# A change to a kernel

A Trainium2 kernel in Tile for eight cores. Each change is traced through the code before it is run; then its result is given, and at the end why.

## The inputs

From the reference program:

~~~python
D_MODEL = 2048
BATCH = 1
SEQ = 256
DEPTH = 1
DIFF_HEADS = 8
DIFF_QK_DIM = 64
DIFF_V_DIM = 2 * DIFF_QK_DIM
DIFF_DIM = DIFF_HEADS * DIFF_V_DIM
Q_BLOCK = 128
RWKV_HEADS = 16
RWKV_HEAD_DIM = 64
RWKV_DIM = RWKV_HEADS * RWKV_HEAD_DIM
DECAY_LORA = 64
AAA_LORA = 64
GATE_LORA = 160
RWKV_IN = 3 * RWKV_DIM + 2 * DECAY_LORA + 2 * AAA_LORA + GATE_LORA
N_MEM = 256
MEM_HEADS = 4
MEM_HEAD_DIM = 256
MEM_DIM = MEM_HEADS * MEM_HEAD_DIM
N_BRANCH = 3
BRANCH_DIM = 1024
D_FF = 5632
CONV_WIDTH = 3
N_IN = 3 * DIFF_DIM + RWKV_IN + MEM_DIM + N_BRANCH * D_MODEL
NORM_EPS = 1e-6
LNX_EPS = 64e-5
kernel_name = "hybrid_diffattn_rwkv7_memxattn_convglu_encoder"
_first_inputs = setup_float32
_narrow_inputs = setup_float32
~~~

The reference program's inputs, by name, type and shape, before any split over the cores:

~~~text
x: bfloat16 [1, 256, 2048]
mem: bfloat16 [1, 256, 2048]
attn_norm_g: bfloat16 [1, 2048]
w_in: bfloat16 [1, 2048, 13728]
diff_qk_g: bfloat16 [1, 2, 2, 64]
diff_lambda: bfloat16 [1, 4, 64]
diff_subln_g: bfloat16 [1, 128]
rwkv_mu: bfloat16 [1, 2, 3488]
rwkv_w0: bfloat16 [1, 2, 1024]
rwkv_w2: bfloat16 [1, 2, 64, 1024]
rwkv_a0: bfloat16 [1, 2, 1024]
rwkv_a2: bfloat16 [1, 2, 64, 1024]
rwkv_g2: bfloat16 [1, 160, 1024]
rwkv_k_k: bfloat16 [1, 1024]
rwkv_k_a: bfloat16 [1, 1024]
rwkv_r_k: bfloat16 [1, 16, 64]
rwkv_lnx_g: bfloat16 [1, 1024]
rwkv_lnx_b: bfloat16 [1, 1024]
mem_norm_g: bfloat16 [1, 2048]
w_mem_kv: bfloat16 [1, 2048, 2048]
mem_qk_g: bfloat16 [1, 2, 256]
w_branch: bfloat16 [1, 3, 1024, 2048]
w_out: bfloat16 [1, 2048, 2048]
ffn_norm_g: bfloat16 [1, 2048]
w_ffn_up: bfloat16 [1, 2048, 11264]
ffn_conv_w: bfloat16 [1, 3, 5632]
ffn_conv_b: bfloat16 [1, 5632]
w_ffn_down: bfloat16 [1, 5632, 2048]
~~~

## The kernel

This version passes the check below. Parts that the changes do not touch are left out, as marked.

~~~python
import numpy as np
import ml_dtypes
from concourse import mybir, bass
BF = mybir.dt.bfloat16
F32 = mybir.dt.float32
AF = mybir.ActivationFunctionType
OP = mybir.AluOpType
AX = mybir.AxisListType
ALL8 = ("core_a", "core_b", "hbm")
GROUPS = [list(range(8))]
DECAY = float(np.exp(-0.5))
def input_shard_spec():
    return {
        "rwkv_w0": (None, None, ALL8),
        "rwkv_w2": (None, None, None, ALL8),
        "rwkv_a0": (None, None, ALL8),
        "rwkv_a2": (None, None, None, ALL8),
        "rwkv_g2": (None, None, ALL8),
        "rwkv_k_k": (None, ALL8),
        "rwkv_k_a": (None, ALL8),
        "rwkv_r_k": (None, ALL8, None),
        "rwkv_lnx_g": (None, ALL8),
# ... lines 23 to 29 left out
def _consts():
# ... lines 31 to 51 left out
    cols["ma16"] = cols["ma"] * np.tile(b16, (1, 2))
# ... lines 53 to 55 left out
    cols["scan"] = np.tile(np.concatenate([(tt % 64 != 0), (tt % 64 != 63)])[None], (128, 1)).astype(float)
# ... lines 57 to 62 left out
def kernel(tc, ins, outs):
# ... lines 64 to 76 left out
    ENG = mybir.EngineType
    es = contextlib.ExitStack()
    with es:
# ... lines 80 to 82 left out
        def w4(shape, name, dt=BF):
            return wp.tile(shape, dt, tag="w4", bufs=11, name=name)
        def w8(shape, name, dt=BF):
            return wp.tile(shape, dt, tag="w8", bufs=9, name=name)
        def T(shape, name, dt=BF):
            return kp.tile(shape, dt, name=name)
        def E1(shape, name, dt=BF):
            return kp.tile(shape, dt, tag="e1", bufs=7, name=name)
        def E2(shape, name, dt=BF):
            return kp.tile(shape, dt, tag="e2", bufs=6, name=name)
        def scr(shape, name, dt=F32, bufs=4):
            return kp.tile(shape, dt, tag="scr", bufs=bufs, name=name)
        def t8(nm):
            return kp.tile([128, 8, 64], BF, tag="t1", bufs=17, name=nm)
        def ps(tag, shape, name, dt=F32):
            return pp.tile(shape, dt, tag=tag, bufs={"pj": 2, "at": 2, "rw": 4}[tag], name=name)
        def lora_off(pid):
            o = pid * 64 - ((pid + 2) // 8) * 32 - ((pid + 1) // 8) * 64
            return o.with_bounds(min_val=0, max_val=352)
        hist = []
        def wdma(o, i, after=None):
            ins_ = nc.sync.dma_start(out=o, in_=i)
            if after is not None:
                tc.add_manual_dep(
# ... lines 107 to 111 left out
            if len(hist) >= 3:
                tc.add_manual_dep(
# ... lines 114 to 119 left out
        def wsplit(o, i, n=2):
            k = o.shape[1]
            st = k // n
            for q in range(n):
                wdma(o[:, q * st : (q + 1) * st], i[:, q * st : (q + 1) * st])
        V, S, G, TE = nc.vector, nc.scalar, nc.gpsimd, nc.tensor
# ... lines 126 to 128 left out
        def C(n, lo=0, hi=None):
            o, w = coff[n]
            return cb[:, o + lo : o + (w if hi is None else hi)]
# ... lines 132 to 154 left out
        cnt = {"A": 8, "B": 0, "C": 0}
        def prow(name, grp, srcs, eng=None):
            t_ = {"A": rA, "B": rB, "C": rC}[grp]
            pcol[name] = (grp, cnt[grp])
            for src in srcs:
                n_, w_ = src.shape
                (eng or G).dma_start(out=t_[cnt[grp] : cnt[grp] + n_, 0:w_], in_=src)
                cnt[grp] += n_
        wl = w4([128, 16, 64], "w_lora")
        wdma(wl[:], win[:, :, bass.ds(lora_off(pid_s) + 6144, 64)])
        wr = {}
        def wload(nm, src, w=128):
            wr[nm] = (w4 if w == 128 else w8)([128, 16, w], "w_" + nm)
            wsplit(wr[nm], src)
        def wcol(c0):
            return win[:, :, bass.ds(pid_s * 128 + c0, 128)]
# ... lines 171 to 198 left out
        def PCV(a_, i):
            o_ = (2 + 5 * a_ + i if i < 5 else 17 + a_) if a_ < 3 else 20 + i
            return pfC[:, o_ : o_ + 1]
# ... lines 202 to 228 left out
        ident = C("ident")
        I32 = mybir.dt.int32
        def newton(ss, n, scale, eps, nm, tok=None):
            v = T([128, n], nm + "_v", F32)
            y_ = T([128, n], nm + "_y", F32)
            t_ = T([128, n], nm + "_t", F32)
            if tok is None:
                V.tensor_scalar(v[:], ss, scale, eps, op0=OP.mult, op1=OP.add if eps > 1e-20 else OP.max)
            else:
                V.scalar_tensor_tensor(v[:], ss, scale, tok[0], op0=OP.mult, op1=OP.mult)
                V.tensor_scalar(v[:], v[:], eps, None, op0=OP.add)
            V.tensor_scalar(
# ... lines 241 to 243 left out
            for _ in range(2):
                V.tensor_tensor(t_[:], y_[:], y_[:], op=OP.mult)
                V.scalar_tensor_tensor(t_[:], t_[:], -0.5, v[:], op0=OP.mult, op1=OP.mult)
                V.scalar_tensor_tensor(y_[:], t_[:], 1.5, y_[:], op0=OP.add, op1=OP.mult)
            if tok is not None:
                V.tensor_tensor(y_[:], y_[:], tok[1], op=OP.mult)
            return y_
        def rowsum(po_, sq, nh):
            o_, _ = coff["bones"]
            r_ = C("ones", 0, 1) if nh == 1 else cb[:, o_ : o_ + 128 : 64]
            TE.matmul(po_, sq, r_, start=True, stop=True)
        def bcast(po_, col):
            TE.matmul(po_, col.broadcast_to([128, 128]), identf[:], start=True, stop=True)
        def bcast_heads(po_, cols, nm):
            ex = T([128, 4, 64], nm + "_ex", F32)
            V.tensor_copy(ex[:], cols.unsqueeze(2).broadcast_to([128, 4, 64]))
            for i in range(2):
                TE.matmul(
                    po_[:, 128 * i : 128 * i + 128], ex[:, 2 * i : 2 * i + 2, :].rearrange("p a b -> p (a b)"),
                    identf[:], start=True, stop=True,
                )
        def bc2(ap):
            return ap.unsqueeze(1).broadcast_to([128, 2, 256])
        def proj(po, w, c0, n, act_t):
            for kt in range(16):
                TE.matmul(po, w[:, kt, c0 : c0 + n], act_t[:, kt, :], start=kt == 0, stop=kt == 15)
        def send(cc, sem, dst, src, pat="R p f -> S p R f"):
            inc = cc.remote_dma_broadcast_einops(dst, src, remote_sem=sem, repeat=pat)
            cc.wait_inc(sem, inc, acquire=[dst])
# ... lines 273 to 292 left out
        xpt = []
        for kg in range(4):
            pt = ps("rw", [128, 4, 256], "xpt", BF)
            xpt.append(pt)
            for j in range(4):
                kt = 4 * kg + j
                for i in range(2):
                    TE.transpose(pt[:, j, 128 * i : 128 * i + 128], xt[i][:, 128 * kt : 128 * kt + 128], ident)
            V.tensor_tensor(
                xg[:, 4 * kg : 4 * kg + 4, :], pt[:],
                ga_f[:, 4 * kg : 4 * kg + 4].unsqueeze(2).broadcast_to([128, 4, 256]), op=OP.mult,
            )
        xs2 = T([128, 2], "xs2", F32)
# ... lines 306 to 311 left out
        xraw = w4([128, 16, 128], "xraw")
        def xraw_part(kg):
            act(xraw[:, 4 * kg : 4 * kg + 4, :], xpt[kg][:, :, bass.ds(half_a * 128, 128)], AF.Copy)
        for kg in range(2):
            xraw_part(kg)
        po = ps("pj", [128, 256], "po_l")
        proj(po[0:64, :], wl, 0, 64, xg)
        prA = ps("at", [128, 16], "prA", BF)
# ... lines 320 to 328 left out
        def PF(n, i=0, w=1):
            grp, o = pcol[n]
            return {"A": pfA, "B": pfB, "C": pfC}[grp][:, o + i : o + i + w]
        V.tensor_copy(rb_x[:], pbc[:])
        muc = T([128, 4], "muc", F32)
        V.tensor_tensor(muc[:], pfA[:, 0:4], pfA[:, 4:8], op=OP.add)
        V.tensor_scalar(muc[:], muc[:], -1.0, 1.0, op0=OP.mult, op1=OP.add)
        def mixa(po, n, c0_, bi):
            pb = pbuf[bi]
            V.tensor_tensor(pb[0:n, 1:257], po, rb_x[0:n, :], op=OP.mult)
            t_ = scr([128, 256], "mixt")
            act(t_[0:n], pb[0:n, 1:257], AF.Copy, scale=c0_)
            return pb, t_
        def mixb(dst, pbt, n, m0_, m1_):
            pb, t_ = pbt
            V.scalar_tensor_tensor(t_[0:n], pb[0:n, 0:256], m0_, t_[0:n], op0=OP.mult, op1=OP.add)
            V.scalar_tensor_tensor(dst, pb[0:n, 2:258], m1_, t_[0:n], op0=OP.mult, op1=OP.add)
        def mix(dst, po, n, m0_, m1_, c0_, bi):
            mixb(dst, mixa(po, n, c0_, bi), n, m0_, m1_)
        lmine = T([64, 256], "lmine")
        mix(lmine[:], po[0:64, :], 64, pfA[0:64, 0:1], pfA[0:64, 4:5], muc[0:64, 0:1], 0)
        (s_,) = c0.sems
        send(c0, s_, gl[:], lmine[:])
        col0.__exit__(None, None, None)
        kah = T([128, 1], "kah", F32)
        V.tensor_scalar(kah[:], PF("ka"), -1.0, 1.0, op0=OP.mult, op1=OP.add)
        w0h = T([128, 4], "w0h", F32)
        V.tensor_scalar(w0h[:], PF("w0", 0, 4), 0.5, None, op0=OP.mult)
        rsx2 = T([128, 2], "rsx2", F32)
        V.tensor_tensor(rsx2[:], rs_x[:], rs_x[:], op=OP.mult)
        half = pid_v % 2
        rsq_x = T([128, 2], "rsq_x", F32)
        V.tensor_copy(rsq_x[:, 0:1], rs_x[:, bass.ds(half, 1)])
        V.tensor_copy(rsq_x[:, 1:2], rsx2[:, bass.ds(half, 1)])
        xq2 = w8([128, 2, 16, 128], "xq2")
        xq, xql = xq2[:, 0], xq2[:, 1]
        for kg in range(2, 4):
            xraw_part(kg)
        sd = C("dist").rearrange("p (a b) -> p a b", a=2)
        nlam = T([128, 1], "nlam", F32)
        lsum = T([128, 2], "lsum", F32)
        def lam1():
            lpr = T([128, 2, 64], "lpr", F32)
            l4 = lamt[:].rearrange("p (a b c) -> p a b c", a=2, b=2)
            V.tensor_tensor(lpr[:], l4[:, :, 0, :], l4[:, :, 1, :], op=OP.mult)
            V.reduce_sum(lsum[:], lpr[:], axis=AX.X)
        def lam2():
            act(lsum[:], lsum[:], AF.Exp)
        def lam3():
            V.tensor_tensor(nlam[:], lsum[:, 1:2], lsum[:, 0:1], op=OP.subtract)
            V.tensor_scalar(nlam[:], nlam[:], -0.2, None, op0=OP.add)
            V.tensor_scalar(C("dist"), C("dist"), slope[:], None, op0=OP.mult)
        def lo4(dst, raw, g_, hi):
            lt = kp.tile([128, 4, 128], F32, tag="lt", bufs=1, name="lt")
            G.tensor_tensor(lt[:], raw, g_.unsqueeze(2).broadcast_to([128, 4, 128]), op=OP.mult)
            G.tensor_tensor(dst, lt[:], hi, op=OP.subtract)
        def xqs():
            for kg in range(4):
                s4 = slice(4 * kg, 4 * kg + 4)
                lo4(xql[:, s4, :], xraw[:, s4, :], ga_b[:, s4], xq[:, s4, :])
        pok = ps("pj", [128, 256], "po_k")
        proj(pok[:], wr["k"], 0, 128, xg)
        mk_ = mixa(pok[:], 128, muc[:, 2:3], 1)
        V.tensor_copy(xq, xg[:, :, bass.ds(half * 128, 128)])
        kT = T([128, 256], "t_k")
        mixb(kT[:], mk_, 128, pfA[:, 2:3], pfA[:, 6:7])
        kkr = T([128, 256], "kkr")
        V.tensor_scalar(kkr[:], kT[:], PF("kk"), None, op0=OP.mult)
        ksq = scr([128, 256], "ksq", BF)
        act(ksq[:], kkr[:], AF.Square)
        por = ps("pj", [128, 256], "po_r")
        proj(por[:], wr["r"], 0, 128, xg)
        mr_ = mixa(por[:], 128, muc[:, 1:2], 0)
        pk = ps("at", [128, 2, 2], "pk")
        for i in range(2):
            rowsum(pk[:, i, :], ksq[:, 128 * i : 128 * i + 128], 2)
        pov = ps("pj", [128, 256], "po_v")
        def vproj(h_):
            for kt in range(8 * h_, 8 * h_ + 8):
                TE.matmul(pov[:], wr["v"][:, kt, :], xg[:, kt, :], start=kt == 0, stop=kt == 15)
        vproj(0)
        rT = T([128, 256], "t_r")
        mixb(rT[:], mr_, 128, pfA[:, 1:2], pfA[:, 5:6])
        H, L = [], []
        tok = {}
        st_ = {"pj": 0, "t": 31.0}
        LAT = {0: 0.0, 1: 1.0, 2: 1.7, 3: 2.8, 6: 5.0, 8: 5.0}
        AVAIL = {"w_dq": 32.5, "w_dk": 35.5, "w_mt": 37.0, "w_mk": 40.5, "w_mv": 43.5, "w_mq": 46.5, "w_dv": 49.5, "wg0": 53.0, "wg2": 56.0, "wg1": 59.0}
        def ready(pre):
            return all((tok.get(p, 1e9) if p not in AVAIL else AVAIL[p]) <= st_["t"] for p in pre)
        def HP(f, pre=(), opens=False, done=None, grp=None, dur=1.05):
            H.append((f, pre, opens, done, grp, dur))
        def LC(*steps):
            L.append([list(steps), 0.0])
        def F(n=1, dt=0.9):
            st_["t"] += dt
            for _ in range(n):
                held = set()
                for i, (f, pre, opens, done, grp, dur) in enumerate(H):
                    if grp not in held and ready(pre) and not (opens and st_["pj"] >= 2):
                        H.pop(i)
                        st_["pj"] += 1 if opens else 0
                        f()
                        st_["t"] += dur
                        if done:
                            tok[done] = st_["t"]
                        break
                    if grp is not None:
                        held.add(grp)
                ran = 0
                for c in L:
                    if ran < 2 and c[0] and c[1] <= st_["t"] and ready(c[0][0][1]):
                        f, pre, done, wait = c[0].pop(0)
                        f()
                        c[1] = st_["t"] + LAT[wait]
                        if done:
                            tok[done] = c[1]
                        ran += 1
        def left():
            return bool(H) or any(c[0] for c in L)
        def mm_pieces(name, shape, mms, step, pre=(), dur=1.05, pres=None):
            for a in range(0, len(mms), step):
                def run(a=a):
                    if a == 0:
                        st_[name] = ps("pj", shape, name)
                    for i in range(a, min(a + step, len(mms))):
                        o_, l_, r_, st, sp = mms[i]
                        TE.matmul(o_(st_[name]), l_, r_, start=st, stop=sp)
                HP(run, pre + ((pres(a),) if pres else ()), a == 0, name if a + step >= len(mms) else None, name, dur)
        def closes(f):
            def g():
                f()
                st_["pj"] -= 1
            return g
        mg_ = w4([128, 16, 128], "mg")
        lo = w4([128, 16, 128], "lo")
        raw = w4([128, 16, 128], "raw")
        mss = T([128, 4], "mss", F32)
        def mtr(kg):
            pt = ps("at", [128, 8, 128], "mpt", BF)
            for j in range(8):
                kt = 8 * kg + j
                TE.transpose(pt[:, j, :], mt[:, 128 * kt : 128 * kt + 128], ident)
            act(raw[:, 8 * kg : 8 * kg + 8, :], pt[:], AF.Copy)
        def mhi(kg):
            s4 = slice(4 * kg, 4 * kg + 4)
            V.tensor_tensor(
                mg_[:, s4, :], raw[:, s4, :], gm_b[:, s4].unsqueeze(2).broadcast_to([128, 4, 128]), op=OP.mult
            )
            lo4(lo[:, s4, :], raw[:, s4, :], gm_b[:, s4], mg_[:, s4, :])
        xqs()
        tok["xq"] = 46.0
        LC((lam1, (), None, 2), (lam2, (), None, 2), (lam3, (), "lam", 1))
        wg, wb, wo_l = {}, {}, []
        def late_loads():
            for n in (0, 2, 1):
                wg[n] = w8([128, 16, 256], f"wg{n}")
                wsplit(wg[n], win[:, :, bass.ds(pid_s * 256 + 7584 + 2048 * n, 256)])
            for n in (0, 2, 1):
                wb[n] = w4([128, 8, 256], f"wb{n}")
                wdma(wb[n][:], ins["w_branch"][0, n].rearrange("(k p) n -> p k n", p=128))
            wo_l.append(w8([128, 16, 256], "wo"))
            wsplit(wo_l[0], ins["w_out"][0].rearrange("(k p) n -> p k n", p=128))
            wdma(xres[:], x0[:, bass.ds(pid_s * 256, 256)].rearrange("(t p) d -> p t d", p=128))
        og, mgt, kv, box = [], [], [], {}
        def open1():
            kv.append(w8([128, 8, 2, 128], "kng", F32))
            kv.append(w4([128, 8, 256], "vg"))
            og[:] = [w4([128, 8, 256], f"og{n}") for n in range(3)]
            box["col1"] = tc.collective(
                replica_groups=GROUPS, shared_outs=[og[0][:], og[1][:], og[2][:], kv[0][:], kv[1][:]], sems=5
            )
            box["c1"] = box["col1"].__enter__()
        def msq(q):
            sq = scr([128, 512], "msq", BF)
            act(sq[:], mt[:, 512 * q : 512 * q + 512], AF.Square, accum_out=mss[:, q : q + 1])
        def k0():
            ms2 = T([128, 1], "ms2", F32)
            V.reduce_sum(ms2[:], mss[:], axis=AX.X)
            st_["rs_m"] = newton(ms2[:], 1, 1.0 / 2048, 1e-6, "rsm")
            r2 = T([128, 1], "rsm2", F32)
            V.tensor_tensor(r2[:], st_["rs_m"][:], st_["rs_m"][:], op=OP.mult)
            st_["rsm2"] = r2
        LC(*[(lambda q=q: msq(q), ("mtr1",), None, 1) for q in range(4)], (k0, (), "k0", 2))
        mm_pieces("pqk", [128, 2, 256], [
            ((lambda po, a_=a_: po[:, a_, :]), wr[nm][:, kt, :], xg[:, kt, :], kt == 0, kt == 15)
            for a_, nm in enumerate(("dq", "dk")) for kt in range(16)], 8, pres=lambda a: ("w_dq", "w_dk")[a // 16])
        LC((lambda: late_loads(), ("mhi3",), None, 1))
        for kg in range(2):
            HP(lambda kg=kg: mtr(kg), ("w_mt",), done=f"mtr{kg}", dur=0.6)
        LC(*[(lambda kg=kg: mhi(kg), (f"mtr{kg // 2}", "prb"), f"mhi{kg}", 1) for kg in range(4)], (lambda: None, (), None, 6), (lambda: None, (), "mlo", 1))
        dqf = T([128, 3, 256], "dqf", F32)
        dqz, dkn = dqf[:, 0:2, :], dqf[:, 2, :]
        G.memset(dqz, 0.0)
        def d1():
            pqk = st_["pqk"]
            dsq = scr([128, 2, 256], "dsq", BF)
            act(dsq[:], pqk[:], AF.Square)
            for m in range(2):
                s = slice(64 * m, 64 * m + 64)
                act(dqz[s, m, :], pqk[s, 0, :], AF.Copy, scale=gq8[s])
            st_["dsq"] = dsq
        gq8 = T([128, 1], "gq8", F32)
        sub8 = T([128, 1], "sub8", F32)
        mqf = T([128, 4], "mqf", F32)
        gfh = T([128, 2], "gfh", F32)
        def d2():
            pss = ps("at", [128, 4, 2], "pss")
            for a_ in range(2):
                for i in range(2):
                    rowsum(pss[:, 2 * a_ + i, :], st_["dsq"][:, a_, 128 * i : 128 * i + 128], 2)
            tk = T([128, 2, 8], "dtok", F32)
            for i, src in enumerate((rsx2, rs_x)):
                V.tensor_copy(
                    tk[:, i, :].rearrange("p (a i m) -> p a i m", a=2, i=2),
                    src[:].unsqueeze(1).unsqueeze(3).broadcast_to([128, 2, 2, 2]),
                )
            st_["drs"] = newton(pss[:].rearrange("p a b -> p (a b)"), 8, 1.0 / 64, 1e-6, "drs", (tk[:, 0, :], tk[:, 1, :]))
        def d3():
            pdk = ps("at", [128, 256], "pdk")
            bcast_heads(pdk, st_["drs"][:, 4:8], "drs")
            tk_ = scr([128, 256], "dktmp")
            act(tk_[:], st_["pqk"][:, 1, :], AF.Copy, scale=PF("dqk", 1))
            V.tensor_tensor(dkn, tk_[:], pdk[:], op=OP.mult)
        LC((d1, ("pqk", "prb"), None, 1), (d2, (), None, 3), (closes(d3), (), "dqk", 2))
        mm_pieces("pmv", [128, 256], [
            ((lambda po: po[:]), mg_[:, kt, :], wr["mv"][:, kt, :], kt == 0, kt == 15) for kt in range(16)], 8, ("mhi3", "w_mv"))
        mvl = T([128, 256], "mvl")
        def mv1():
            act(mvl[:], st_["pmv"][:], AF.Copy, scale=st_["rs_m"][:])
            send(box["c1"], box["c1"].sems[4], kv[1][:], mvl[:])
        LC((closes(mv1), ("pmv", "k0", "open1"), "mv", 6))
        mm_pieces("pmk", [128, 2, 128], [
            ((lambda po, fh=fh: po[:, fh, :]), wr["mk"][:, kt, 128 * fh : 128 * fh + 128], (mg_, lo)[q][:, kt, :],
             q == 0 and kt == 0, q == 1 and kt == 15)
            for fh in range(2) for q in range(2) for kt in range(16)], 16, ("mhi3", "w_mk"), pres=lambda a: "mlo" if a // 16 % 2 else "mhi3")
        def k1():
            sq = scr([128, 2, 128], "mksq", BF)
            act(sq[:], st_["pmk"][:], AF.Square)
            tk_ = scr([128, 2, 128], "mktmp")
            for fh in range(2):
                act(tk_[:, fh, :], st_["pmk"][:, fh, :], AF.Copy, scale=mqf[:, 2 + fh : 3 + fh])
            st_["mksq"], st_["mkt"] = sq, tk_
        def k2():
            pmr = ps("at", [128, 1], "pmr")
            for fh in range(2):
                TE.matmul(pmr[:], st_["mksq"][:, fh, :], C("ones", 0, 1), start=fh == 0, stop=fh == 1)
            st_["mrk"] = newton(pmr[:], 1, 1.0 / 256, 1e-6, "mrk", (st_["rsm2"][:], st_["rs_m"][:]))
        knl = T([128, 2, 128], "knl", F32)
        def k3():
            pmb = ps("at", [128, 128], "pmb")
            bcast(pmb[:], st_["mrk"][:])
            V.tensor_tensor(knl[:], st_["mkt"][:], pmb[:].unsqueeze(1).broadcast_to([128, 2, 128]), op=OP.mult)
            send(box["c1"], box["c1"].sems[3], kv[0][:].rearrange("p r a t -> p r (a t)"), knl[:].rearrange("p a t -> p (a t)"))
        LC((closes(k1), ("pmk", "k0"), None, 1), (k2, (), None, 3), (k3, ("open1",), "mk", 6))
        LC((lambda: open1(), ("mhi3",), "open1", 0))
        mm_pieces("pmq", [128, 2, 128], [
            ((lambda po, fh=fh: po[:, fh, :]), wr["mq"][:, kt, 128 * fh : 128 * fh + 128], (xq, xql)[q][:, kt, :],
             q == 0 and kt == 0, q == 1 and kt == 15)
            for fh in range(2) for q in range(2) for kt in range(16)], 16, ("xq", "w_mq"))
        mqn = T([128, 2, 128], "mqn", F32)
        def q1():
            sq = scr([128, 2, 128], "mqsq", BF)
            act(sq[:], st_["pmq"][:], AF.Square)
            for fh in range(2):
                act(mqn[:, fh, :], st_["pmq"][:, fh, :], AF.Copy, scale=mqf[:, fh : fh + 1])
            st_["mqsq"] = sq
        def q2():
            pmr = ps("at", [128, 1], "pmr2")
            for fh in range(2):
                TE.matmul(pmr[:], st_["mqsq"][:, fh, :], C("ones", 0, 1), start=fh == 0, stop=fh == 1)
            st_["mrq"] = newton(pmr[:], 1, 1.0 / 256, 1e-6, "mrq", (rsq_x[:, 1:2], rsq_x[:, 0:1]))
        LC((closes(q1), ("pmq",), None, 1), (q2, (), "mq", 3))
        mm_pieces("pvv", [128, 2, 128], [
            ((lambda po, i=i: po[:, i, :]), xg[:, kt, 128 * i : 128 * i + 128], wr["dv"][:, kt, :], kt == 0, kt == 15)
            for i in range(2) for kt in range(16)], 16, ("w_dv",))
        dv = T([128, 2, 128], "dv")
        def dv1():
            for i in range(2):
                act(dv[:, i, :], st_["pvv"][:, i, :], AF.Copy, scale=rs_x[:, i : i + 1])
        LC((closes(dv1), ("pvv",), "dv", 1))
        aT = E1([128, 2, 256], "aT")
        def da1(qt):
            p_ = ps("at", [128, 2, 256], "pss2")
            for m in range(2):
                TE.matmul(p_[:, m, :], dqz[:, m, 128 * qt : 128 * qt + 128], dkn, start=True, stop=True)
            st_["pss2"] = p_
# ... lines 616 to 629 left out
        def da3(qt):
            e_, mx = st_["de"], st_["dmx"]
            V.reciprocal(mx[:, 4:6], mx[:, 2:4])
            V.tensor_tensor(mx[:, 5:6], mx[:, 5:6], nlam[:], op=OP.mult)
            V.tensor_scalar(e_[:, 0, :], e_[:, 0, :], mx[:, 4:5], None, op0=OP.mult)
            at_ = kp.tile([128, 256], BF, tag="ap", bufs=2, name=f"at_{qt}")
            V.scalar_tensor_tensor(at_[:], e_[:, 1, :], mx[:, 5:6], e_[:, 0, :], op0=OP.mult, op1=OP.add)
            st_["at"] = at_
        def da4(qt):
            pT = ps("at", [128, 2, 128], "paT", BF)
            for kt in range(2):
                TE.transpose(pT[:, kt, :], st_["at"][:, 128 * kt : 128 * kt + 128], ident)
            act(aT[:, :, 128 * qt : 128 * qt + 128], pT[:], AF.Copy)
        def da5():
            pod = ps("at", [128, 256], "pod")
            for kt in range(2):
                TE.matmul(pod[:], dv[:, kt, :], aT[:, kt, :], start=kt == 0, stop=kt == 1)
            osq = scr([128, 256], "osq", BF)
            act(osq[:], pod[:], AF.Square)
            od = scr([128, 256], "od")
            act(od[:], pod[:], AF.Copy, scale=sub8[:])
            st_["od"], st_["osq"] = od, osq
        def da6():
            pos = ps("at", [128, 2], "pos")
            for i in range(2):
                rowsum(pos[:, i : i + 1], st_["osq"][:, 128 * i : 128 * i + 128], 1)
            st_["orr"] = newton(pos[:], 2, 1.0 / 128, 1e-6, "orr")
        o_df = T([128, 256], "o_df")
        def da7():
            ors = ps("at", [128, 256], "ors")
            for i in range(2):
                bcast(ors[:, 128 * i : 128 * i + 128], st_["orr"][:, i : i + 1])
            V.tensor_tensor(o_df[:], st_["od"][:], ors[:], op=OP.mult)
            send(box["c1"], box["c1"].sems[0], og[0][:], o_df[:])
        LC(*[(lambda f=f, qt=qt: f(qt), ("dqk", "lam"), None, w) for qt in range(2) for f, w in ((da1, 1), (da2, 3), (da3, 2), (da4, 1))],
           (da5, ("dv",), None, 1), (da6, (), None, 3), (da7, ("open1",), "og0", 8))
        pair_t = (pid_t // 2) * 2
# ... lines 667 to 678 left out
            st_["me"], st_["mmx"] = e_, mx
        def ma2():
            mx = st_["mmx"]
            V.reciprocal(mx[:, 2:3], mx[:, 1:2])
            pr_ = kp.tile([128, 256], BF, tag="ap", bufs=2, name="mpr")
            V.tensor_scalar(pr_[:], st_["me"][:], mx[:, 2:3], None, op0=OP.mult)
            st_["mpr"] = pr_
        pair_a = (pid_a // 2) * 2
        mv = T([128, 2, 256], "mv")
        def ma3():
            act(mv[:], kv[1][:, bass.ds(pair_a, 2), :], AF.Copy)
            pT = ps("at", [128, 2, 128], "pmT", BF)
            for kt in range(2):
                TE.transpose(pT[:, kt, :], st_["mpr"][:, 128 * kt : 128 * kt + 128], ident)
            mT = T([128, 2, 128], "mT")
            act(mT[:], pT[:], AF.Copy)
            st_["mT"] = mT
        def ma4():
            pom = ps("at", [128, 2, 128], "pom")
            for fh in range(2):
                for kt in range(2):
                    TE.matmul(pom[:, fh, :], mv[:, kt, 128 * fh : 128 * fh + 128], st_["mT"][:, kt, :], start=kt == 0, stop=kt == 1)
            o_mm = T([128, 256], "o_mm")
            act(o_mm[:], pom[:].rearrange("p a b -> p (a b)"), AF.Copy)
            send(box["c1"], box["c1"].sems[2], og[2][:], o_mm[:])
        LC((ma1, ("mk", "mq"), None, 3), (ma2, (), None, 2), (ma3, ("mv",), None, 1), (ma4, (), "og2", 8))
        tgt = T([128, 3, 2, 256], "tgt")
        def gate_e(n, j):
            z_ = scr([128, 256], "zg")
            V.tensor_tensor(z_[:], st_[f"pg{n}{j}"][:], rb_x[:], op=OP.mult)
            act(tgt[:, n, j, :], z_[:], AF.Tanh, scale=0.5)
        for n in (0, 2):
            for j in range(2):
                for a in range(2):
                    def run(n=n, j=j, a=a):
                        if a == 0:
                            st_[f"pg{n}{j}"] = ps("pj", [128, 256], "pgate")
                        for kt in range(8 * a, 8 * a + 8):
                            TE.matmul(st_[f"pg{n}{j}"][:], wg[n][:, kt, 128 * j : 128 * j + 128], xg[:, kt, :], start=kt == 0, stop=kt == 15)
                    HP(run, (f"wg{n}",), a == 0, f"pg{n}{j}" if a else None, f"pg{n}{j}")
                LC((closes(lambda n=n, j=j: gate_e(n, j)), (f"pg{n}{j}",), f"tg{n}{j}", 1))
        def gate1_mm(th, j):
            sl = slice(128 * th, 128 * th + 128)
            if j == 0:
                st_[f"pg1{th}"] = ps("pj", [128, 2, 128], "pgate1")
            for kt in range(16):
                TE.matmul(st_[f"pg1{th}"][:, j, :], wg[1][:, kt, 128 * j : 128 * j + 128], xg[:, kt, sl], start=kt == 0, stop=kt == 15)
        def gate1_e(th):
            sl = slice(128 * th, 128 * th + 128)
            z_ = scr([128, 2, 128], "zg1")
            V.tensor_tensor(z_[:], st_[f"pg1{th}"][:], rb_x[:, sl].unsqueeze(1).broadcast_to([128, 2, 128]), op=OP.mult)
            act(tgt[:, 1, :, sl], z_[:], AF.Tanh, scale=0.5)
        for j in range(2):
            HP(lambda j=j: gate1_mm(0, j), ("wg1",), j == 0, "pg10" if j else None, "pg10")
        LC((closes(lambda: gate1_e(0)), ("pg10",), "tg10", 1))
        msum = E2([128, 2, 256], "msum", F32)
        def branch(n, th, first):
            sl = slice(128 * th, 128 * th + 128)
            pb2 = ps("pj", [128, 2, 128], "pbr")
            for j in range(2):
                for k_ in range(8):
                    if n == 2:
                        r_ = og[2][:].rearrange("p r (a t) -> p r a t", a=2)[:, 2 * (k_ // 2) + th, k_ % 2, :]
                    else:
                        r_ = og[n][:, k_, sl]
                    TE.matmul(pb2[:, j, :], wb[n][:, k_, 128 * j : 128 * j + 128], r_, start=k_ == 0, stop=k_ == 7)
            if first:
                V.scalar_tensor_tensor(msum[:, :, sl], tgt[:, n, :, sl], 1.0, pb2[:], op0=OP.add, op1=OP.mult)
            else:
                t_ = scr([128, 2, 128], "gt")
                V.scalar_tensor_tensor(t_[:], tgt[:, n, :, sl], 1.0, pb2[:], op0=OP.add, op1=OP.mult)
                V.tensor_tensor(msum[:, :, sl], msum[:, :, sl], t_[:], op=OP.add)
        for n in (0, 2):
            HP(lambda n=n: branch(n, 0, n == 0), (f"og{n}", f"tg{n}0", f"tg{n}1"))
        def prb():
            prB = ps("at", [128, 32], "prB", BF)
            TE.transpose(prB[:, 0:nB], rB[0:nB, :], cb[0:nB, 0:nB])
            V.tensor_copy(pfB[:, 0:nB], prB[:, 0:nB])
            V.tensor_copy(gm_b[:], PF("gm", 0, 16))
            V.tensor_scalar(gq8[:], PF("dqk"), 0.125, None, op0=OP.mult)
            V.tensor_scalar(sub8[:], PF("sub"), 0.8, None, op0=OP.mult)
            V.tensor_scalar(mqf[:, 0:2], PF("mqk", 0, 2), 1.0 / 16, None, op0=OP.mult)
            V.tensor_copy(mqf[:, 2:4], PF("mqk", 2, 2))
        def prc():
            prC = ps("at", [128, 32], "prC", BF)
            TE.transpose(prC[:], rC[:], cb[0:32, 0:32])
            V.tensor_copy(pfC[:], prC[:])
            V.tensor_scalar(gfh[:], PF("gf", 0, 2), 0.5, None, op0=OP.mult)
        LC((prc, ("mq",), None, 1))
        L.insert(0, L.pop())
        LC((prb, (), "prb", 1))
        L.insert(0, L.pop())
        krs = newton(pk[:].rearrange("p a b -> p (a b)"), 4, 1.0, 1e-24, "krs")
        tw = T([64, 2, 256], "tw")
        act(tw[:], gl[:, 0:2, :], AF.Tanh)
        th1 = E2([128, 2, 256], "th1", F32)
        ta = E1([128, 2, 256], "ta")
        pz = ps("at", [128, 2, 256], "pz")
        for d in range(2):
            TE.matmul(pz[:, d, :], wls[:, d, :], tw[:, d, :], start=True, stop=True)
        pa = ps("at", [128, 2, 256], "pa")
        for d in range(2):
            TE.matmul(pa[:, d, :], wls[:, 2 + d, :], gl[:, 2 + d, :], start=True, stop=True)
        vproj(1)
        pkb = ps("rw", [128, 256], "pkb")
        bcast_heads(pkb, krs[:], "krs")
        for d in range(2):
            act(th1[:, d, :], pz[:, d, :], AF.Tanh, scale=0.5, bias=w0h[:, d : d + 1])
        for d in range(2):
            act(ta[:, d, :], pa[:, d, :], AF.Tanh, scale=0.5, bias=w0h[:, 2 + d : 3 + d])
        Lc = E2([128, 2, 256], "Lc", F32)
        scn = C("scan")
        V.tensor_scalar(th1[:, 0, :], th1[:, 0, :], 1.0, None, op0=OP.add)
        V.tensor_tensor_scan(Lc[:, 0, :], scn[:, 0:256], th1[:, 0, :], 0.0, op0=OP.mult, op1=OP.add)
        V.tensor_scalar(th1[:, 1, :], th1[:, 1, :], 1.0, None, op0=OP.add)
        V.tensor_tensor_scan(
            Lc[:, 1, :][:, ::-1], scn[:, 256:512][:, ::-1], th1[:, 1, :][:, ::-1], 0.0, op0=OP.mult, op1=OP.add
        )
        kkn = T([128, 256], "kkn")
        V.tensor_tensor(kkn[:], kkr[:], pkb[:], op=OP.mult)
        Pi = E1([128, 2, 256], "Pi")
        iP = E1([128, 2, 256], "iP")
        for d in range(2):
            act(iP[:, d, :], Lc[:, d, :], AF.Exp, scale=DECAY / 2)
            act(Pi[:, d, :], Lc[:, d, :], AF.Exp, scale=-DECAY / 2)
        V.tensor_scalar(ta[:], ta[:], 0.5, 0.5, op0=OP.mult, op1=OP.add)
        kdir = E1([128, 2, 256], "kdir")
        V.tensor_scalar(kdir[:], ta[:], PF("ka"), kah[:], op0=OP.mult, op1=OP.add)
        V.tensor_tensor(ta[:], ta[:], bc2(kkn[:]), op=OP.mult)
        def fl2(t):
            return t[:].rearrange("p a b -> p (a b)")
        BE, KA = t8("BE"), t8("KA")
        V.tensor_tensor(fl2(BE), fl2(ta), fl2(iP), op=OP.mult)
        AR = E2([128, 8, 2, 64], "AR")
        kk4 = kkn[:].rearrange("p (n t) -> p n t", t=64)
        for d in range(2):
            e_ = slice(0, 1) if d == 0 else slice(63, 64)
            act(AR[:, 4 * d : 4 * d + 4, 0, e_], kk4[:, :, e_], AF.Copy)
        for d in range(2):
            a_, pv_ = AR[:, 4 * d : 4 * d + 4, 0, :], Pi[:, d, :].rearrange("p (n t) -> p n t", t=64)
            lo_, hi_ = slice(0, 63), slice(1, 64)
            V.tensor_tensor(
                a_[:, :, hi_ if d == 0 else lo_], pv_[:, :, lo_ if d == 0 else hi_], kk4[:, :, hi_ if d == 0 else lo_], op=OP.mult
            )
            V.tensor_tensor(AR[:, 4 * d : 4 * d + 4, 1, :], pv_, rT[:].rearrange("p (n t) -> p n t", t=64), op=OP.mult)
        mv_ = mixa(pov[:], 128, muc[:, 3:4], 1)
        vT = T([128, 256], "t_v")
        mixb(vT[:], mv_, 128, pfA[:, 3:4], pfA[:, 7:8])
        F(4)
        def smm(dst, lf, rf, extra=None, plist=range(8)):
            for p in plist:
                for h in range(2):
                    s = slice(64 * h, 64 * h + 64)
                    TE.matmul(dst(p)[s], lf(p)[s], rf(p)[s], start=True, stop=extra is None)
                    if extra is not None:
                        lf2, rf2 = extra
                        TE.matmul(dst(p)[s], lf2(p)[s], rf2(p)[s], start=False, stop=True)
        def tr64(dst, src, plist=range(8)):
            for p in plist:
                for h in range(2):
                    s = slice(64 * h, 64 * h + 64)
                    TE.transpose(dst(p)[s], src(p)[s], cb[s, coff["ident"][0] + 64 * h : coff["ident"][0] + 64 * h + 64])
        def b8(n):
            return C(n).unsqueeze(1).broadcast_to([128, 8, 64])
        mg = C("mg")
        ma = C("ma")
        NM = E2([128, 8, 128], "NM")
        KM = E2([128, 8, 128], "KM")
        def gram_mm(L_, d):
            pg = ps("rw", [128, 4, 128], "pg")
            smm(lambda p: pg[:, p - 4 * d, :], lambda p: L_[:, p, :],
                lambda p: AR[:, p, :, :].rearrange("q a b -> q (a b)"), plist=range(4 * d, 4 * d + 4))
            return pg
        def gram_ev(dst, d, pg):
            V.tensor_tensor(
                dst[:, 4 * d : 4 * d + 4, :], pg[:],
                mg[:, 128 * d : 128 * d + 128].unsqueeze(1).broadcast_to([128, 4, 128]), op=OP.mult,
            )
        An = t8("An")
        N0, A0, L1, L1T, L2T = t8("N0"), t8("A0"), t8("L1"), t8("L1T"), t8("L2T")
        X, TX = t8("X0"), t8("TX0")
        def msk(n, d):
            return C(n)[:, 64 * d : 64 * d + 64].unsqueeze(1).broadcast_to([128, 4, 64])
# ... lines 862 to 868 left out
        N_ = NM[:, :, 0:64]
        def early1():
            for d in range(2):
                V.tensor_tensor(An[:, 4 * d : 4 * d + 4, :], pA[:, 4 * d : 4 * d + 4, :], msk("ma", d), op=OP.mult)
            V.tensor_tensor(TX[:], b8("i64"), A0[:], op=OP.subtract)
            V.tensor_tensor(X[:], b8("i64"), N0[:], op=OP.subtract)
        def early2():
            for d in range(2):
                gram_ev(NM, d, pgs[d])
        def kam():
            V.tensor_tensor(kdir[:], kdir[:], bc2(kT[:]), op=OP.mult)
            V.tensor_tensor(fl2(KA), fl2(kdir), fl2(iP), op=OP.mult)
            G.tensor_copy(PC[:, 0:4], Piv[:, 0, :, 63])
            G.tensor_copy(PC[:, 4:8], Piv[:, 1, :, 0])
        PC = T([128, 8], "PC", F32)
        Piv = Pi[:].rearrange("q d (n t) -> q d n t", t=64)
        def sq_mm(nc_, ac_):
            pn = ps("rw", [128, 8, 64], "pn")
            smm(lambda p: pn[:, p, :], lambda p: ac_[:, p, :], lambda p: nc_[:, p, :])
            pa_ = ps("rw", [128, 8, 64], "pa_")
            smm(lambda p: pa_[:, p, :], lambda p: nc_[:, p, :], lambda p: ac_[:, p, :])
            return pn, pa_
        def sq_ev(pn, pa_, lv):
            N2, A2 = t8(f"N2_{lv}"), t8(f"A2_{lv}")
            V.tensor_copy(N2[:], pn[:])
            act(A2[:], pa_[:], AF.Copy)
            return N2, A2
# ... lines 896 to 903 left out
        tokV = T([128, 4, 64], "tokV")
        tg = T([64, 3, 256], "tg")
        def toks1():
            pt1 = ps("rw", [128, 2, 8, 64], "pt1", BF)
            tr64(lambda p: pt1[:, 0, p, :], lambda p: AR[:, p, 0, :])
            tr64(lambda p: pt1[:, 1, p, :], lambda p: BE[:, p, :])
            act(tokA[:, :, 0, :], pt1[:, 0], AF.Copy)
            act(tokB[:], pt1[:, 1], AF.Copy)
        def toks2():
            pt2 = ps("rw", [128, 12, 64], "pt2", BF)
            tr64(lambda p: pt2[:, p, :], lambda p: KA[:, p, :])
            tr64(lambda p: pt2[:, 8 + p, :], lambda p: vT[:, 64 * p : 64 * p + 64], plist=range(4))
            act(tokV[:], pt2[:, 8:12, :], AF.Copy)
            act(tg[:], gl[:, 4:7, :], AF.Tanh, scale=0.5)
            act(tokK[:], pt2[:, 0:8, :], AF.Copy)
        def toks3():
            pmv = ps("rw", [128, 8, 64], "pmv")
            smm(lambda p: pmv[:, p, :], lambda p: KM[:, p, 0:64], lambda p: tokV[:, p % 4, :])
            act(tokA[:, :, 1, :], pmv[:], AF.Copy)
        def gramk():
            pgs = [gram_mm(KA, d) for d in range(2)]
            for d in range(2):
                gram_ev(KM, d, pgs[d])
        def masks():
            V.tensor_tensor(L1T[:], An[:], b8("b32"), op=OP.mult)
            V.tensor_tensor(L1[:], N_, b8("b32"), op=OP.mult)
            V.tensor_tensor(L2T[:], An[:], b8("b64"), op=OP.mult)
        for lv in range(3):
# ... lines 932 to 942 left out
            X, TX = Xn, TXn
# ... lines 944 to 950 left out
        py = ps("rw", [128, 8, 64], "py")
# ... lines 952 to 966 left out
        X, TX = Xn, TXn
# ... lines 968 to 977 left out
        R = t8("R")
        V.tensor_tensor(R[:], X[:], pz3[:], op=OP.subtract)
        F(2)
        QR = E2([128, 8, 2, 64], "QR")
# ... lines 982 to 992 left out
        XM = t8("XM")
# ... lines 994 to 996 left out
            extra=(lambda p: tokK[:, p, :], lambda p: tokV[:, p % 4, :]))
        Psi = E2([128, 8, 64], "Psi", F32)
        V.tensor_tensor(Psi[:], pS[:], PC[:].unsqueeze(2).broadcast_to([128, 8, 64]), op=OP.mult)
        ST = t8("ST")
        V.tensor_copy(ST[:, 1, :], Psi[:, 0, :])
        V.tensor_copy(ST[:, 6, :], Psi[:, 7, :])
        prt = ps("rw", [128, 8, 64], "prt")
        smm(lambda p: prt[:, p, :], lambda p: QR[:, p, 0, :], lambda p: NM[:, p, 64:128])
        RT_ = t8("RT_")
        def hop(st):
            pst = ps("rw", [128, 2, 64], "pst")
            for d, (p, nx) in enumerate(((st + 1, st + 2), (6 - st, 5 - st))):
                smm(lambda p_: pst[:, d, :], lambda p_: XM[:, p, :], lambda p_: ST[:, p, :], plist=(p,))
                V.scalar_tensor_tensor(
                    ST[:, nx, :], pst[:, d, :], PC[:, p : p + 1], Psi[:, p, :], op0=OP.mult, op1=OP.add
                )
        pY = ps("rw", [128, 4, 64], "pY")
        for h in range(2):
            s = slice(64 * h, 64 * h + 64)
            TE.matmul(pY[s].rearrange("p a b -> p (a b)"), zer[s], kkn[s], start=True, stop=False)
        hop(0)
        V.tensor_tensor(RT_[:], prt[:], AR[:, :, 1, :], op=OP.add)
        for n in range(4):
            for h in range(2):
                s = slice(64 * h, 64 * h + 64)
                for d in range(2):
                    p = 4 * d + n
                    TE.matmul(pY[s, n, :], QR[s, p, 1, :], NM[s, p, 64:128], start=False, stop=False)
                    TE.matmul(pY[s, n, :], tokV[s, n, :], KM[s, p, 64:128], start=False, stop=False)
        def yadd(p, stop):
            for h in range(2):
                s = slice(64 * h, 64 * h + 64)
                TE.matmul(pY[s, p % 4, :], ST[s, p, :], RT_[s, p, :], start=False, stop=stop)
        hop(1)
        for p in (1, 6, 2, 5):
            yadd(p, False)
        F(1)
        yadd(3, False)
        yadd(4, True)
        yb = T([128, 256], "yb")
        V.tensor_copy(yb[:], pY[:].rearrange("p a b -> p (a b)"))
        rkp = scr([128, 256], "rkp", BF)
        V.scalar_tensor_tensor(rkp[:], rT[:], PF("rk"), kT[:], op0=OP.mult, op1=OP.mult)
        pm = ps("rw", [128, 256], "pm")
        TE.matmul(pm[:], C("cent"), yb[:], start=True, stop=True)
        ysq = scr([128, 256], "ysq", BF)
        act(ysq[:], pm[:], AF.Square)
        pb_ = ps("rw", [128, 256], "pb_")
        TE.matmul(pb_[:], C("bones"), rkp[:], start=True, stop=True)
        pv = ps("rw", [128, 2, 2], "pv")
        for i in range(2):
            rowsum(pv[:, i, :], ysq[:, 128 * i : 128 * i + 128], 2)
        yc = E1([128, 256], "yc", F32)
        act(yc[:], pm[:], AF.Copy, scale=PF("lg"))
        yr = newton(pv[:].rearrange("p a b -> p (a b)"), 4, 1.0 / 64, 64e-5, "yr")
        V.tensor_scalar(tg[:], tg[:], 0.5, 0.5, op0=OP.mult, op1=OP.add)
        pgg = ps("rw", [128, 256], "pgg")
        for i in range(3):
            TE.matmul(pgg[:], wls[:, 4 + i, :], tg[:, i, :], start=i == 0, stop=i == 2)
        gg = E1([128, 256], "gg", F32)
        act(gg[:], pgg[:], AF.Copy)
        F(1)
        yrs = ps("rw", [128, 256], "yrs")
        bcast_heads(yrs, yr[:], "yr")
        bon = E1([128, 256], "bon", F32)
        V.tensor_tensor(bon[:], pb_[:], vT[:], op=OP.mult)
        V.tensor_scalar(bon[:], bon[:], PF("lb"), None, op0=OP.add)
        V.tensor_tensor(yc[:], yc[:], yrs[:], op=OP.mult)
        V.tensor_tensor(yc[:], yc[:], bon[:], op=OP.add)
        o_rw = T([128, 256], "o_rw")
        V.tensor_tensor(o_rw[:], yc[:], gg[:], op=OP.mult)
        send(box["c1"], box["c1"].sems[1], og[1][:], o_rw[:])
        while left():
            F(1)
        c1, col1 = box["c1"], box["col1"]
        col1.__exit__(None, None, None)
        h2g = w8([128, 2, 8, 2, 128], "h2g")
        sg = T([128, 8, 2], "sg", F32)
        mgt[:] = [w4([128, 8, 2, 128], f"mgt{i}") for i in range(2)]
        col2 = tc.collective(
            replica_groups=GROUPS, shared_outs=[mgt[0][:], mgt[1][:], h2g[:, 0], h2g[:, 1], sg[:]], sems=5
        )
        c2 = col2.__enter__()
        mbh = T([128, 2, 2, 128], "mbh")
        for th in range(2):
            sl = slice(128 * th, 128 * th + 128)
            if th == 1:
                for j in range(2):
                    gate1_mm(1, j)
                gate1_e(1)
                branch(0, 1, True)
                branch(2, 1, False)
            pb2 = ps("pj", [128, 2, 128], "pbr1")
            for j in range(2):
                for k_ in range(8):
                    TE.matmul(pb2[:, j, :], wb[1][:, k_, 128 * j : 128 * j + 128], og[1][:, k_, sl], start=k_ == 0, stop=k_ == 7)
            t_ = scr([128, 2, 128], "gt1")
            V.scalar_tensor_tensor(t_[:], tgt[:, 1, :, sl], 1.0, pb2[:], op0=OP.add, op1=OP.mult)
            V.tensor_tensor(mbh[:, th], msum[:, :, sl], t_[:], op=OP.add)
            send(c2, c2.sems[3 + th], mgt[th][:].rearrange("p r a t -> p r (a t)"), mbh[:, th].rearrange("p a t -> p (a t)"))
        FT = [(0, 128), (128, 128), (256, 128), (384, 128), (512, 128), (640, 64)]
        wu = []
        for q in range(6):
            nk = 3 if q < 5 else 1
            w_ = (w8 if q < 5 else w4)([128, nk, 2, 640], f"wu{q}")
            for a_ in range(2):
                wdma(w_[:, :, a_, :], wup[:, 3 * q : 3 * q + nk, bass.ds(pid_s * 704 + 5632 * a_, 640)])
            wu.append(w_)
        x2 = E1([128, 2, 256], "x2")
        x2s = E1([128, 2, 256], "x2s")
        h2h = T([128, 2, 2, 128], "h2h")
        pssq = ps("rw", [128, 2], "pssq")
        for th in range(2):
            sl = slice(128 * th, 128 * th + 128)
            pw = ps("at", [128, 2, 128], "pwo")
            for j in range(2):
                TE.matmul(pw[:, j, :], xres[:, th, 128 * j : 128 * j + 128], C("ident2"), start=True, stop=False)
                for kt in range(16):
                    TE.matmul(pw[:, j, :], wo_l[0][:, kt, 128 * j : 128 * j + 128], mgt[th][:, kt // 2, kt % 2, :], start=False, stop=kt == 15)
            act(h2h[:, th, 0, :], pw[:, 0, :], AF.Copy, scale=gfh[:, 0:1])
            last_h2 = V.tensor_scalar(h2h[:, th, 1, :], pw[:, 1, :], gfh[:, 1:2], None, op0=OP.mult)
            send(c2, c2.sems[th], h2g[:, th].rearrange("p r a t -> p r (a t)"), h2h[:, th].rearrange("p a t -> p (a t)"))
            V.tensor_scalar(x2[:, :, sl], pw[:], 0.5, None, op0=OP.mult)
            act(x2s[:, :, sl], pw[:], AF.Square, scale=0.5)
        wrem = w4([128, 16, 2, 64], "wrem")
        for a_ in range(2):
            wdma(wrem[:, :, a_, :], wup[:, :, bass.ds(pid_s * 704 + 5632 * a_ + 640, 64)], last_h2)
        wd = []
        dview = ins["w_ffn_down"][0].rearrange("(r f) n -> f r n", r=8)
        for (f0, n_) in FT:
            w_ = w4([128, 8, 256], "wd")
            wdma(w_[0:n_], dview[f0 : f0 + n_])
            wd.append(w_)
        ag = []
        for q in range(3):
            w_ = w8([128, 2, 8, 256], f"ag{q}")
            ag += [w_[:, 0], w_[:, 1]]
        ofg = [w4([128, 8, 256], f"ofg{i}") for i in range(2)]
        pus = {}
        def up_mm(i, th=None):
            f0, n_ = FT[i]
            if i not in pus:
                pus[i] = ps(("pj", "at")[i % 2], [128, 2, 256], "pu")
            pu = pus[i]
            for a_ in range(2 if i < 5 else 1):
                for kt in range(16):
                    l_ = wu[kt // 3][:, kt % 3, a_, f0 : f0 + 128] if i < 5 else wrem[:, kt].rearrange("p a f -> p (a f)")
                    if th is None:
                        TE.matmul(pu[:, a_, :], l_, h2g[:, :, kt // 2, kt % 2, :], start=kt == 0, stop=kt == 15)
                    else:
                        TE.matmul(pu[:, a_, 128 * th : 128 * th + 128], l_, h2g[:, th, kt // 2, kt % 2, :], start=kt == 0, stop=kt == 15)
        def ssq():
            for th in range(2):
                for j in range(2):
                    TE.matmul(pssq[:, th : th + 1], x2s[:, j, 128 * th : 128 * th + 128], C("ones", 0, 1), start=j == 0, stop=j == 1)
            V.tensor_copy(scol[:], pssq[:])
            send(c2, c2.sems[2], sg[:], scol[:])
            col2.__exit__(None, None, None)
# ... lines 1155 to 1164 left out
        def rb2_make():
            s2t = T([128, 2], "s2t", F32)
            V.reduce_sum(s2t[:], sg[:].rearrange("p r t -> p t r"), axis=AX.X)
            rs2 = newton(s2t[:], 2, 1.0 / 2048, 1e-6, "rs2")
            pr2 = ps("rw", [128, 256], "pr2")
            for i in range(2):
                bcast(pr2[:, 128 * i : 128 * i + 128], rs2[:, i : i + 1])
            V.tensor_copy(rb2[:], pr2[:])
        def up_ev(i):
# ... lines 1174 to 1186 left out
            ac = kp.tile([128, 256], BF, tag="ac", bufs=3, name=f"ac{i}")
# ... lines 1188 to 1197 left out
        def down(i, t_):
            n_ = FT[i][1]
            for r_ in range(8):
                TE.matmul(pd[t_][:], ag[i][0:n_, r_, 128 * t_ : 128 * t_ + 128], wd[i][0:n_, r_, :], start=False, stop=i == 5 and r_ == 7)
# ... lines 1202 to 1221 left out
~~~

## The check

Each version is built for the chip and then run in the instruction-level simulator with its race detector on. The run must end, and the outputs must be finite and agree with the reference within bounds. A version can fail by a data race, a semaphore race, a deadlock, NaN or inf, wrong values, a read of memory that it has not written, or a refusal by the build. The simulator fills memory that was never written with NaN and refuses most reads of bytes that still belong to an earlier tile. Tile gives a tile its slot at its first write; tiles of one tag take their slots in the order in which the code first writes them, while other ready work may be reordered; a deadlock over slots is found when the kernel is built. The race detector takes semaphore waits and drains, with what follows from them, as order. Queue order serves between TensorE's matmuls and transposes, except in the row-tile case below; on another engine it does not order a compute instruction's write after an earlier compute instruction's read, whatever the distance. It also counts as data races, when nothing orders them, two engines on one PSUM bank and 32-partition quadrant, reads included; two matmuls from different row tiles of one tiling mode into one bank and quadrant; and two Pool instructions in which different Q7 cores both read or both write the same 16 partitions, the cores being counted from each operand's start partition. A wait on an engine's compute instruction covers its earlier compute instructions. Most reads of SBUF or PSUM bytes last written under another tensor's name are refused, padding included.

## Change 1, to the kernel above

~~~diff
--- before.py
+++ after.py
@@ -411,7 +411,7 @@
         mixb(rT[:], mr_, 128, pfA[:, 1:2], pfA[:, 5:6])
         H, L = [], []
         tok = {}
-        st_ = {"pj": 0, "t": 31.0}
+        st_ = {"pj": 0, "t": 36.0}
         LAT = {0: 0.0, 1: 1.0, 2: 1.7, 3: 2.8, 6: 5.0, 8: 5.0}
         AVAIL = {"w_dq": 32.5, "w_dk": 35.5, "w_mt": 37.0, "w_mk": 40.5, "w_mv": 43.5, "w_mq": 46.5, "w_dv": 49.5, "wg0": 53.0, "wg2": 56.0, "wg1": 59.0}
         def ready(pre):
@@ -420,8 +420,9 @@
             H.append((f, pre, opens, done, grp, dur))
         def LC(*steps):
             L.append([list(steps), 0.0])
-        def F(n=1, dt=0.9):
+        def F(n=1, dt=0.5):
             st_["t"] += dt
+            t0 = st_["t"]
             for _ in range(n):
                 held = set()
                 for i, (f, pre, opens, done, grp, dur) in enumerate(H):
@@ -444,6 +445,7 @@
                         if done:
                             tok[done] = c[1]
                         ran += 1
+            st_["t"] = max(st_["t"], t0 + 0.7)
         def left():
             return bool(H) or any(c[0] for c in L)
         def mm_pieces(name, shape, mms, step, pre=(), dur=1.05, pres=None):
@@ -477,8 +479,7 @@
             )
             lo4(lo[:, s4, :], raw[:, s4, :], gm_b[:, s4], mg_[:, s4, :])
         xqs()
-        tok["xq"] = 46.0
-        LC((lam1, (), None, 2), (lam2, (), None, 2), (lam3, (), "lam", 1))
+        tok["xq"] = 34.0
         wg, wb, wo_l = {}, {}, []
         def late_loads():
             for n in (0, 2, 1):
@@ -510,13 +511,13 @@
             V.tensor_tensor(r2[:], st_["rs_m"][:], st_["rs_m"][:], op=OP.mult)
             st_["rsm2"] = r2
         LC(*[(lambda q=q: msq(q), ("mtr1",), None, 1) for q in range(4)], (k0, (), "k0", 2))
+        for kg in range(2):
+            HP(lambda kg=kg: mtr(kg), ("w_mt",), done=f"mtr{kg}", dur=0.6)
+        LC(*[(lambda kg=kg: mhi(kg), (f"mtr{kg // 2}", "prb"), f"mhi{kg}", 1) for kg in range(4)], (lambda: None, (), None, 6), (lambda: None, (), "mlo", 1))
         mm_pieces("pqk", [128, 2, 256], [
             ((lambda po, a_=a_: po[:, a_, :]), wr[nm][:, kt, :], xg[:, kt, :], kt == 0, kt == 15)
             for a_, nm in enumerate(("dq", "dk")) for kt in range(16)], 8, pres=lambda a: ("w_dq", "w_dk")[a // 16])
         LC((lambda: late_loads(), ("mhi3",), None, 1))
-        for kg in range(2):
-            HP(lambda kg=kg: mtr(kg), ("w_mt",), done=f"mtr{kg}", dur=0.6)
-        LC(*[(lambda kg=kg: mhi(kg), (f"mtr{kg // 2}", "prb"), f"mhi{kg}", 1) for kg in range(4)], (lambda: None, (), None, 6), (lambda: None, (), "mlo", 1))
         dqf = T([128, 3, 256], "dqf", F32)
         dqz, dkn = dqf[:, 0:2, :], dqf[:, 2, :]
         G.memset(dqz, 0.0)
@@ -530,6 +531,7 @@
             st_["dsq"] = dsq
         gq8 = T([128, 1], "gq8", F32)
         sub8 = T([128, 1], "sub8", F32)
+        LC((lam1, (), None, 2), (lam2, (), None, 2), (lam3, (), "lam", 1))
         mqf = T([128, 4], "mqf", F32)
         gfh = T([128, 2], "gfh", F32)
         def d2():
@@ -1067,7 +1069,7 @@
         V.tensor_tensor(o_rw[:], yc[:], gg[:], op=OP.mult)
         send(box["c1"], box["c1"].sems[1], og[1][:], o_rw[:])
         while left():
-            F(1)
+            F(1, 0.1)
         c1, col1 = box["c1"], box["col1"]
         col1.__exit__(None, None, None)
         h2g = w8([128, 2, 8, 2, 128], "h2g")
~~~

### Trace

1. Hunks in order.
 - `st_["t"]` starts at 36.0 instead of 31.0.
 - `F` has `dt=0.5`, records `t0`, and ends with `max(st_["t"], t0 + 0.7)`.
 - `tok["xq"]` becomes 34.0, and the lam chain leaves the front of `L`.
 - `mtr` and the `mhi` chain move ahead of `pqk` in `H`, and ahead of `late_loads` in `L`.
 - The lam chain re-enters after `late_loads`, before the d chain.
 - The tail loop calls `F(1, 0.1)`.
 - No shape, tag, bank or semaphore is edited. Only the emission order changes, and with it the order in which `pj`, `at` and `scr` tiles and `msum` are first written.

2. Does anything early lose its producer? `prb` is first in `L` with `()`. In `F(4)`, t=36.5 and the first trip runs pqk piece 0 (37.55), then `prb` (token 38.55) and `lam1`. `mtr` runs on trips 2 and 3, and `mhi0` needs `prb`. So `gm_b` and `gq8` are written before use, and `mqf` before `q1`. This closes.

3. Are `wg` or `box` used before creation? Taking single `F` calls, `mhi3` gets token 43.9. `late_loads` runs at 47.2 and `open1` at 47.7. Gates wait for 53.0, and sends wait on `open1`. `late_loads` still precedes `open1`, so the `w4`/`w8` order does not turn round.

4. Does moving lam hurt `da1`? It waits on `("dqk", "lam")`. Lam's token is 48.2, and `d3` sets dqk at 52.85. This closes.

5. Which of og0 and og2 gets its token first? This matters because `branch(n, 0, n == 0)` has `first` only for n=0, and the two HP entries have `grp` None. Nothing holds branch 2 behind branch 0: its `pre` is only `("og2", "tg20", "tg21")`. Some calls of `F` are in left-out lines, so two spacings are worked.

6. Spacing of `F(1)` calls.
 - pmk ends at 57.35 and `k1` runs. `k2` runs at 58.9, and `k3` at 62.0 (mk 67.0). `q2` gives mq 66.35.
 - `da1(0)` runs at 54.25, `da2` at 55.8, `da3` at 58.9. `da4` misses 60.45 (it needs 60.6), then loses a trip to `ran < 2`, and runs at 63.55.
 - The second pass has `da1` at 65.1, `da2` at 66.65, `da3` at 69.75, `da4` at 72.85.
 - `ma1` runs at 68.2, `ma2` at 71.3. At 74.4 `da5` and `ma3` run on the same trip.
 - `ma4` runs at 75.95, so og2 = 80.95. `da6` runs on that trip too, but wait 3 is 2.8, so `da7` runs at 79.05 and og0 = 84.05.
 - The gates drain: pg10 ends at 80.6. From 80.95 to 84.05 the scan of `H` finds branch 0 not ready and branch 2 ready, so it runs branch 2.

7. Spacing of `F(2)` calls. `da5` and `ma3` again share a trip, at 72.5. `ma4` at 74.05 gives og2 = 79.05. `da7` cannot run before 76.85, so og0 is at least 81.85. pg10 ends at 75.1, so `H` is otherwise empty in the window, and idle trips of about 0.8 land in it. The order is the same.

8. Is this merely the old order? With the old constants and single calls, `da7` runs at 79.45 (og0 84.45) while `ma2` runs on that very trip; `ma4` comes later, with og2 near 88. Branch 0 was therefore emitted first. The change reverses it: MA catches up through the earlier pmk/pmq, while DA is not gaining as much.

9. Consequence. `branch(2, 0, False)` emits `V.tensor_tensor(msum[:, :, sl], msum[:, :, sl], t_[:], op=OP.add)`. The printed writers of `msum` are the `first` line and this one. `branch(0, 1, True)` comes after the loop and covers the other half. So the add reads columns 0–127 of both j before any write under that name. `msum` is an E2 tile, whose slot is fresh (NaN) or still holds another tile's bytes. Branch 0 would later overwrite the sum, losing branch 2's term.

10. Other places. A late `gt` in `scr` with an open `pj` tile could deadlock, but `tg10` closes pg10 at 80.6, before branch 2. `prc` follows mq, and `gfh` is used after the loop. The tail loop always advances t, so it ends. The TE, Act and Vector operands are unchanged. The Trainium skill does not say anything about this Python list scheduling.

11. Weighing. The first fault expected is the Vector read of unwritten `msum` in branch 2, ahead of any wrong value. The doubt is the left-out `F` calls, which could shift the two tokens. The forecast is a refused read of unwritten or foreign bytes.

Verdict before the run: it reads memory that it has not written, or goes out of bounds (chance of passing: 14 in 100).

### Result

The version read memory that it had not written, or went out of bounds.

~~~text
concourse.bass_interp.WorkerFailure: Worker process crashed during simulation: 1 (exit code 1), 2 (exit code 1), 3 (exit code 1), 4 (exit code 1), 5 (exit code 1), 8 (exit code 1)
Worker 1 raised RuntimeError: Attempt to read data for sbuf tensor msum_426 (id: 87) accessed memory that's potentially conflicting with
- tokA_686 (line 92, id: 128)
(The other workers' errors are in this exception's `raised`, and on stderr.)
~~~

## Trying a fix

Step 9, resting on steps 5 to 7, found this fault: worker 1's `msum_426` (id 87) is read by branch 2's add before branch 0 writes it, on bytes still owned by `tokA_686` (id 128). Branch 2 must stay behind branch 0; a shared `grp` supplies that order.

~~~diff
--- before.py
+++ after.py
@@ -752,5 +752,5 @@
                 V.tensor_tensor(msum[:, :, sl], msum[:, :, sl], t_[:], op=OP.add)
         for n in (0, 2):
-            HP(lambda n=n: branch(n, 0, n == 0), (f"og{n}", f"tg{n}0", f"tg{n}1"))
+            HP(lambda n=n: branch(n, 0, n == 0), (f"og{n}", f"tg{n}0", f"tg{n}1"), grp="msum0")
         def prb():
             prB = ps("at", [128, 32], "prB", BF)
~~~

While branch 0 waits for `og0`, the scan of `H` adds `msum0` to `held`, so branch 2 cannot pass it. `L` still advances, so `da7` runs and the loop ends. Columns 0 to 127 of `msum` are then written before the add, and no tile is added. The build already accepted the other reordering; a race that the crash hid, or a slot fault of the patched order at its own build, is the remaining risk, and a small one. Chance of passing: 87 in 100.

The patched version passed the check.

The run confirms that `grp="msum0"` clears the refused read and that no fault hid behind it in the check; the patched version was not run on a chip. The patch cures the fault: the write now precedes the add in every schedule. It gives up only the chance to place branch 2 in the wait for `og0`. After the loop, `branch(0, 1, True)` already precedes `branch(2, 1, False)`, so that half needs no mending.

## Why change 1 failed

The rule comes from the code: only the call with `first` true writes `msum[:, :, sl]` without reading it, and `F` passes over an unready entry whose `grp` is None. Before the change only the time estimates and branch 0's place ahead of branch 2 in `H` kept the two calls in order.

A chip would be harmed too (not run): branch 0's later write replaces the sum, so branch 2's term is lost for columns 0 to 127.

The trace in hindsight. Steps 6, 7 and 9 decided it, and they hold: `og2` falls due before `og0`, branch 2 is not held, and its add reads `msum` first.

The two spacings were assumed, since some `F` calls are left out, and step 11 kept that doubt. The message names no instruction, but the patched line can act only by holding branch 2 behind branch 0, and that version passes, so the real order also put branch 2 first. Of step 9's two alternatives, the slot held another tile's bytes.

To carry over. When a change retunes the time estimates of a Python list scheduler like `F`, recount which entry becomes ready first wherever one entry initializes a tile and another accumulates into it, and check that a `grp` or token enforces that order.
